# Expert stage: block table, index-list addressing, loop waits on the sync and GpSimd queues, and the end-of-stage wait

A Trainium2 kernel in raw Bass, reviewed for correctness before it was run.

## The reference

~~~python
import jax, jax.numpy as jnp
from jax import lax
import numpy as np
D_MODEL = 1024
BATCH = 1
SEQ = 128
DEPTH = 1
DEC_BATCH = 1
DEC_SEQ = 512
PAST_LEN = 128
GRID_W = 64
N_BRANCH = 4
BRANCH_WIDTH = D_MODEL // 4
FT_GROUPS = 4
FT_GROUP = BRANCH_WIDTH // FT_GROUPS
RW_HEAD = 64
RW_HEADS = BRANCH_WIDTH // RW_HEAD
RW_LORA_W = 32
RW_LORA_A = 32
RW_LORA_G = 64
RW_GN_EPS = 64e-5
GLA_HEADS = 4
GLA_DV = BRANCH_WIDTH // GLA_HEADS
GLA_DK = GLA_DV // 2
GLA_KEY_WIDTH = GLA_HEADS * GLA_DK
GLA_RANK = 16
GLA_TAU = 16.0
GLA_CHUNK = 64
CONV_W = 3
N_EXPERTS = 64
EXPERT_FF = 256
SHARED_FF = 256
TOP_K = 8
N_GROUPS = 8
TOPK_GROUPS = 4
ROUTED_SCALE = 2.5
MOE_BLOCK = 128
NORM_EPS = 1e-6
IN_SIZES = (BRANCH_WIDTH,
            BRANCH_WIDTH, BRANCH_WIDTH, BRANCH_WIDTH,
            2 * RW_LORA_W, 2 * RW_LORA_A, RW_LORA_G,
            GLA_KEY_WIDTH, GLA_KEY_WIDTH, BRANCH_WIDTH,
            2 * GLA_RANK, BRANCH_WIDTH,
            BRANCH_WIDTH, BRANCH_WIDTH, BRANCH_WIDTH,
            N_BRANCH * D_MODEL)
IN_WIDTH = sum(IN_SIZES)
kernel_name = 'hybrid_fourier_rwkv7_gla_conv_moe_dit_step'
def rmsnorm(x, g):
    xf = x.astype(jnp.float32)
    y = xf * lax.rsqrt(jnp.mean(xf * xf, axis=-1, keepdims=True) + NORM_EPS)
    return (y * g).astype(x.dtype)
def swiglu(x, w_gate, w_up, w_down):
    return (jax.nn.silu(x @ w_gate) * (x @ w_up)) @ w_down
def ada_modulation(cvec, w_mod, b_mod):
    m = jax.nn.silu(cvec) @ w_mod + b_mod
    return jnp.split(m[:, None, :], 6, axis=-1)
def fourier_mixer(u, grid):
    B, L, _ = u.shape
    uf = u.astype(jnp.float32).reshape(B, L, FT_GROUPS, FT_GROUP)
    if grid:
        rows = L // GRID_W
        y = jnp.fft.fftn(uf.reshape(B, rows, GRID_W, FT_GROUPS, FT_GROUP), axes=(1, 2, 4), norm='ortho').real
    else:
        y = jnp.fft.fftn(uf, axes=(1, 3), norm='ortho').real
    return y.reshape(B, L, BRANCH_WIDTH)
def rwkv7_scan(r, w, k, v, a, b, s0):
    def step(S, xs):
        rt, wt, kt, vt, at, bt = xs
        sa = jnp.einsum('bhvk,bhk->bhv', S, at)
        S = S * wt[:, :, None, :] + sa[..., None] * bt[:, :, None, :] + vt[..., None] * kt[:, :, None, :]
        return S, jnp.einsum('bhvk,bhk->bhv', S, rt)
    xs = tuple(jnp.swapaxes(t, 0, 1) for t in (r, w, k, v, a, b))
    s_final, y = lax.scan(step, s0, xs)
    return jnp.swapaxes(y, 0, 1), s_final
def rwkv7_mixer(r, k, v, w_dn, a_dn, g_dn, p, s0):
    B, L, _ = r.shape
    f32 = jnp.float32
    heads = lambda t: t.reshape(B, L, RW_HEADS, RW_HEAD)
    r, k, v = r.astype(f32), k.astype(f32), v.astype(f32)
    w_dn = w_dn.astype(f32).reshape(B, L, 2, RW_LORA_W)
    a_dn = a_dn.astype(f32).reshape(B, L, 2, RW_LORA_A)
    kk = heads(k * p['rw_k_k'])
    kk = kk / jnp.maximum(jnp.sqrt(jnp.sum(kk * kk, axis=-1, keepdims=True)), 1e-12)
    rh, vh = heads(r), heads(v)
    ys, bonus, finals = [], [], []
    for d in range(2):
        log_w = -jax.nn.softplus(-(p['rw_w0'][d] + jnp.tanh(w_dn[:, :, d]) @ p['rw_w_up'][d])) - 0.5
        decay = heads(jnp.exp(-jnp.exp(log_w)))
        a = jax.nn.sigmoid(p['rw_a0'][d] + a_dn[:, :, d] @ p['rw_a_up'][d])
        kd = heads(k * (1.0 + (a - 1.0) * p['rw_k_a']))
        seq = (rh, decay, kd, vh, -kk, kk * heads(a))
        if d == 1:
            seq = tuple(jnp.flip(t, axis=1) for t in seq)
        y, s_final = rwkv7_scan(*seq, s0[:, d])
        ys.append(jnp.flip(y, axis=1) if d == 1 else y)
        bonus.append(jnp.sum(rh * kd * p['rw_r_k'], axis=-1, keepdims=True) * vh)
        finals.append(s_final)
    y = ys[0] + ys[1]
    mu = jnp.mean(y, axis=-1, keepdims=True)
    var = jnp.mean(jnp.square(y - mu), axis=-1, keepdims=True)
    y = ((y - mu) * lax.rsqrt(var + RW_GN_EPS)).reshape(B, L, BRANCH_WIDTH) * p['rw_ln_w'] + p['rw_ln_b']
    y = y + (bonus[0] + bonus[1]).reshape(B, L, BRANCH_WIDTH)
    g = jax.nn.sigmoid(g_dn.astype(f32)) @ p['rw_g_up']
    return y * g, jnp.stack(finals, axis=1)
def to_chunks(t):
    B, L, H, X = t.shape
    return jnp.transpose(t.reshape(B, L // GLA_CHUNK, GLA_CHUNK, H, X), (1, 0, 3, 2, 4))
def gla_chunked(q, k, v, log_a, s0):
    B, L, H, _ = q.shape
    qc, kc, vc, lc = to_chunks(q), to_chunks(k), to_chunks(v), to_chunks(log_a)
    b = jnp.cumsum(lc, axis=3)
    causal = jnp.tril(jnp.ones((GLA_CHUNK, GLA_CHUNK), dtype=bool))
    rel = jnp.where(causal[:, :, None], b[..., :, None, :] - b[..., None, :, :], -jnp.inf)
    scores = jnp.einsum('nbhik,nbhjk,nbhijk->nbhij', qc, kc, jnp.exp(rel))
    o_intra = jnp.einsum('nbhij,nbhjv->nbhiv', scores, vc)
    b_last = b[..., -1:, :]
    q_dec = qc * jnp.exp(b)
    k_dec = kc * jnp.exp(b_last - b)
    chunk_decay = jnp.exp(b_last[..., 0, :])
    def step(S, xs):
        qd, kd, vv, cd = xs
        o = jnp.einsum('bhik,bhkv->bhiv', qd, S)
        S = S * cd[..., None] + jnp.einsum('bhjk,bhjv->bhkv', kd, vv)
        return S, o
    s_final, o_inter = lax.scan(step, s0, (q_dec, k_dec, vc, chunk_decay))
    o = o_intra + o_inter
    return jnp.transpose(o, (1, 0, 3, 2, 4)).reshape(B, L, H, -1), s_final
def gla_mixer(q, k, v, a_dn, g, p, s0):
    B, L, _ = q.shape
    f32 = jnp.float32
    q = q.astype(f32).reshape(B, L, GLA_HEADS, GLA_DK) * (GLA_DK ** -0.5)
    k = k.astype(f32).reshape(B, L, GLA_HEADS, GLA_DK)
    v = v.astype(f32).reshape(B, L, GLA_HEADS, GLA_DV)
    a_dn = a_dn.astype(f32).reshape(B, L, 2, GLA_RANK)
    outs, finals = [], []
    for d in range(2):
        log_a = jax.nn.log_sigmoid(a_dn[:, :, d] @ p['gla_a_up'][d] + p['gla_a_b'][d]) / GLA_TAU
        seq = (q, k, v, log_a.reshape(B, L, GLA_HEADS, GLA_DK))
        if d == 1:
            seq = tuple(jnp.flip(t, axis=1) for t in seq)
        o, s_final = gla_chunked(*seq, s0[:, d])
        outs.append(jnp.flip(o, axis=1) if d == 1 else o)
        finals.append(s_final)
    o = outs[0] + outs[1]
    o = o * lax.rsqrt(jnp.mean(o * o, axis=-1, keepdims=True) + NORM_EPS)
    o = o.reshape(B, L, BRANCH_WIDTH) * p['gla_norm'] * jax.nn.silu(g.astype(f32))
    return o, jnp.stack(finals, axis=1)
def short_conv_mixer(b, c, x, w):
    z = c * x
    zp = jnp.pad(z, ((0, 0), (1, 1), (0, 0)))
    return b * (w[0] * zp[:, :-2] + w[1] * zp[:, 1:-1] + w[2] * zp[:, 2:])
def token_mixing(h, p, s_rwkv, s_gla, grid):
    B, L, _ = h.shape
    cuts = np.cumsum(IN_SIZES)[:-1].tolist()
    (ft_u, rw_r, rw_k, rw_v, rw_wd, rw_ad, rw_gd,
     gl_q, gl_k, gl_v, gl_ad, gl_g,
     sc_b, sc_c, sc_x, merge_logits) = jnp.split(h @ p['w_in'], cuts, axis=-1)
    y_ft = fourier_mixer(ft_u, grid)
    y_rw, fin_rwkv = rwkv7_mixer(rw_r, rw_k, rw_v, rw_wd, rw_ad, rw_gd, p, s_rwkv)
    y_gl, fin_gla = gla_mixer(gl_q, gl_k, gl_v, gl_ad, gl_g, p, s_gla)
    y_sc = short_conv_mixer(sc_b, sc_c, sc_x, p['conv_w'])
    branches = jnp.stack([t.astype(h.dtype) for t in (y_ft, y_rw, y_gl, y_sc)], axis=2)
    proj = jnp.einsum('blnc,ncd->blnd', branches, p['w_branch'])
    gates = jax.nn.sigmoid(merge_logits.reshape(B, L, N_BRANCH, D_MODEL))
    merged = jnp.sum(gates * proj, axis=2)
    return merged @ p['w_out'], fin_rwkv, fin_gla
def routed_experts(t, idx, gate, wg, wu, wd):
    T, K = idx.shape
    D = t.shape[-1]
    A = T * K
    flat_e = idx.reshape(A)
    order = jnp.argsort(flat_e)
    e_sorted = flat_e[order]
    counts = jnp.bincount(flat_e, length=N_EXPERTS)
    starts = jnp.cumsum(counts) - counts
    padded = (counts + MOE_BLOCK - 1) // MOE_BLOCK * MOE_BLOCK
    pad_end = jnp.cumsum(padded)
    pad_start = pad_end - padded
    slot = pad_start[e_sorted] + (jnp.arange(A) - starts[e_sorted])
    n_blocks = -(-A // MOE_BLOCK) + N_EXPERTS
    P = n_blocks * MOE_BLOCK
    slot_tok = jnp.full((P,), T, jnp.int32).at[slot].set((order // K).astype(jnp.int32))
    slot_gate = jnp.zeros((P,), t.dtype).at[slot].set(gate.reshape(A)[order])
    blk_expert = jnp.minimum(jnp.searchsorted(pad_end, jnp.arange(n_blocks) * MOE_BLOCK, side='right'), N_EXPERTS - 1)
    t_pad = jnp.concatenate([t, jnp.zeros((1, D), t.dtype)], axis=0)
    def block(args):
        tok, g, e = args
        xb = t_pad[tok]
        hb = jax.nn.silu(xb @ wg[e]) * (xb @ wu[e])
        return (hb @ wd[e]) * g[:, None]
    yb = lax.map(block, (slot_tok.reshape(n_blocks, MOE_BLOCK), slot_gate.reshape(n_blocks, MOE_BLOCK), blk_expert))
    out = jnp.zeros((T + 1, D), yb.dtype).at[slot_tok].add(yb.reshape(P, D))
    return out[:T]
def moe_ffn(h, p):
    B, L, D = h.shape
    t = h.reshape(B * L, D)
    T = t.shape[0]
    scores = jax.nn.sigmoid((t @ p['w_router']).astype(jnp.float32))
    sel = scores + p['b_router'].astype(jnp.float32)
    grp_score = jnp.sum(lax.top_k(sel.reshape(T, N_GROUPS, N_EXPERTS // N_GROUPS), 2)[0], axis=-1)
    _, top_g = lax.top_k(grp_score, TOPK_GROUPS)
    gmask = jnp.sum(jax.nn.one_hot(top_g, N_GROUPS, dtype=jnp.float32), axis=1) > 0
    emask = jnp.repeat(gmask, N_EXPERTS // N_GROUPS, axis=-1)
    _, idx = lax.top_k(jnp.where(emask, sel, -jnp.inf), TOP_K)
    w = jnp.take_along_axis(scores, idx, axis=-1)
    w = w / jnp.sum(w, axis=-1, keepdims=True) * ROUTED_SCALE
    routed = routed_experts(t, idx, w.astype(t.dtype), p['we_gate'], p['we_up'], p['we_down'])
    shared = swiglu(t, p['ws_gate'], p['ws_up'], p['ws_down'])
    return (routed + shared).reshape(B, L, D)
def trunk_layer(x, mods, p, s_rwkv, s_gla, grid):
    shift_a, scale_a, gate_a, shift_f, scale_f, gate_f = mods
    h = rmsnorm(x, p['g_norm_mix']) * (1.0 + scale_a) + shift_a
    mix, fin_rwkv, fin_gla = token_mixing(h, p, s_rwkv, s_gla, grid)
    x = x + (gate_a * mix).astype(x.dtype)
    h = rmsnorm(x, p['g_norm_ffn']) * (1.0 + scale_f) + shift_f
    x = x + (gate_f * moe_ffn(h, p)).astype(x.dtype)
    return x, fin_rwkv, fin_gla
def setup_inputs(seed: int = 0) -> dict:
    key = jax.random.key(seed)
    ks = iter(jax.random.split(key, 48))
    nrm = lambda shape, s: jax.random.normal(next(ks), shape, jnp.float32) * s
    D = D_MODEL
    BW = BRANCH_WIDTH
    return {
        'x_prompt': nrm((BATCH, SEQ, D), 1.0),
        'x_sample': nrm((DEC_BATCH, DEC_SEQ, D), 1.0),
        'state_rwkv': nrm((DEC_BATCH, DEPTH, 2, RW_HEADS, RW_HEAD, RW_HEAD), 0.1),
        'state_gla': nrm((DEC_BATCH, DEPTH, 2, GLA_HEADS, GLA_DK, GLA_DV), 0.1),
        'c': nrm((DEC_BATCH, D), 1.0),
        'c_ctx': nrm((D,), 1.0),
        'w_mod': nrm((DEPTH, D, 6 * D), 0.5 * D ** -0.5),
        'b_mod': nrm((DEPTH, 6 * D), 0.02),
        'g_norm_mix': 1.0 + nrm((DEPTH, D), 0.05),
        'g_norm_ffn': 1.0 + nrm((DEPTH, D), 0.05),
        'w_in': nrm((DEPTH, D, IN_WIDTH), D ** -0.5),
        'rw_w0': nrm((DEPTH, 2, BW), 0.5),
        'rw_w_up': nrm((DEPTH, 2, RW_LORA_W, BW), RW_LORA_W ** -0.5),
        'rw_a0': nrm((DEPTH, 2, BW), 0.5),
        'rw_a_up': nrm((DEPTH, 2, RW_LORA_A, BW), RW_LORA_A ** -0.5),
        'rw_g_up': nrm((DEPTH, RW_LORA_G, BW), RW_LORA_G ** -0.5),
        'rw_k_k': 0.85 + nrm((DEPTH, BW), 0.05),
        'rw_k_a': 1.0 + nrm((DEPTH, BW), 0.05),
        'rw_r_k': nrm((DEPTH, RW_HEADS, RW_HEAD), 0.1),
        'rw_ln_w': 1.0 + nrm((DEPTH, BW), 0.05),
        'rw_ln_b': nrm((DEPTH, BW), 0.02),
        'gla_a_up': nrm((DEPTH, 2, GLA_RANK, GLA_KEY_WIDTH), GLA_RANK ** -0.5),
        'gla_a_b': nrm((DEPTH, 2, GLA_KEY_WIDTH), 0.5),
        'gla_norm': 1.0 + nrm((DEPTH, BW), 0.05),
        'conv_w': nrm((DEPTH, CONV_W, BW), 0.5),
        'w_branch': nrm((DEPTH, N_BRANCH, BW, D), BW ** -0.5),
        'w_out': nrm((DEPTH, D, D), D ** -0.5),
        'w_router': nrm((DEPTH, D, N_EXPERTS), D ** -0.5),
        'b_router': nrm((DEPTH, N_EXPERTS), 0.01),
        'we_gate': nrm((DEPTH, N_EXPERTS, D, EXPERT_FF), D ** -0.5),
        'we_up': nrm((DEPTH, N_EXPERTS, D, EXPERT_FF), D ** -0.5),
        'we_down': nrm((DEPTH, N_EXPERTS, EXPERT_FF, D), EXPERT_FF ** -0.5),
        'ws_gate': nrm((DEPTH, D, SHARED_FF), D ** -0.5),
        'ws_up': nrm((DEPTH, D, SHARED_FF), D ** -0.5),
        'ws_down': nrm((DEPTH, SHARED_FF, D), SHARED_FF ** -0.5),
        'g_final': 1.0 + nrm((D,), 0.05),
    }
def reference(x_prompt, x_sample, state_rwkv, state_gla, c, c_ctx,
              w_mod, b_mod, g_norm_mix, g_norm_ffn, w_in,
              rw_w0, rw_w_up, rw_a0, rw_a_up, rw_g_up, rw_k_k, rw_k_a, rw_r_k, rw_ln_w, rw_ln_b,
              gla_a_up, gla_a_b, gla_norm, conv_w, w_branch, w_out,
              w_router, b_router, we_gate, we_up, we_down, ws_gate, ws_up, ws_down, g_final):
    f32 = jnp.float32
    layers = [dict(w_mod=w_mod[l], b_mod=b_mod[l], g_norm_mix=g_norm_mix[l], g_norm_ffn=g_norm_ffn[l],
                   w_in=w_in[l], rw_w0=rw_w0[l], rw_w_up=rw_w_up[l], rw_a0=rw_a0[l], rw_a_up=rw_a_up[l],
                   rw_g_up=rw_g_up[l], rw_k_k=rw_k_k[l], rw_k_a=rw_k_a[l], rw_r_k=rw_r_k[l],
                   rw_ln_w=rw_ln_w[l], rw_ln_b=rw_ln_b[l], gla_a_up=gla_a_up[l], gla_a_b=gla_a_b[l],
                   gla_norm=gla_norm[l], conv_w=conv_w[l], w_branch=w_branch[l], w_out=w_out[l],
                   w_router=w_router[l], b_router=b_router[l], we_gate=we_gate[l], we_up=we_up[l],
                   we_down=we_down[l], ws_gate=ws_gate[l], ws_up=ws_up[l], ws_down=ws_down[l])
              for l in range(DEPTH)]
    B = x_prompt.shape[0]
    zero_rwkv = jnp.zeros((B, 2, RW_HEADS, RW_HEAD, RW_HEAD), f32)
    zero_gla = jnp.zeros((B, 2, GLA_HEADS, GLA_DK, GLA_DV), f32)
    h = x_prompt
    ctx_rwkv, ctx_gla = [], []
    for l in range(DEPTH):
        p = layers[l]
        mods = ada_modulation(c_ctx[None, :], p['w_mod'], p['b_mod'])
        h, fin_rwkv, fin_gla = trunk_layer(h, mods, p, zero_rwkv, zero_gla, False)
        ctx_rwkv.append(fin_rwkv)
        ctx_gla.append(fin_gla)
    y_prompt = rmsnorm(h, g_final)
    new_state_rwkv = jnp.stack(ctx_rwkv, axis=1)
    new_state_gla = jnp.stack(ctx_gla, axis=1)
    z = x_sample
    for l in range(DEPTH):
        p = layers[l]
        mods = ada_modulation(c, p['w_mod'], p['b_mod'])
        z, _, _ = trunk_layer(z, mods, p, state_rwkv[:, l].astype(f32), state_gla[:, l].astype(f32), True)
    y_sample = rmsnorm(z, g_final)
    return (y_prompt, y_sample, new_state_rwkv, new_state_gla)
_drawn_inputs = setup_inputs
def setup_inputs(seed=0):
    import zlib
    import numpy as np
    out = dict(_drawn_inputs(seed))
    spreads = {}
    factors = {'state_rwkv': 33.621,
     'state_gla': 36.167,
     'rw_k_k': 32.534,
     'rw_ln_w': 3.079,
     'rw_ln_b': 14.486,
     'gla_norm': 2.875}
    for name, (base, spread) in spreads.items():
        noise = np.random.default_rng([zlib.crc32(name.encode()), seed]).standard_normal(out[name].shape)
        drawn = base * np.exp(spread * noise) if base else spread * noise
        out[name] = __import__('jax').numpy.asarray(drawn.astype(out[name].dtype))
    for name, factor in factors.items():
        out[name] = (out[name] * factor).astype(out[name].dtype)
    return out
~~~

## The kernel before

This version passed the check below.

Parts that the change does not touch are left out, as marked.

~~~python
from contextlib import ExitStack
import numpy as np
import concourse.bass as bass
from concourse import mybir
F32, U32, I32 = mybir.dt.float32, mybir.dt.uint32, mybir.dt.int32
ALU = mybir.AluOpType
ACT = mybir.ActivationFunctionType
AX = mybir.AxisListType
P = 128
D = 1024
KD = D // P
T_LAT, T_CTX = 512, 128
T = T_LAT + T_CTX
NT = T // P
CTX = NT - 1
BW = 256
NB = 4
EPS = 1e-6
(U_, R_, K_, V_, WA, GDGA, GQ, GK, GV, GG, SB_, SC_, SX) = (0, 2, 4, 6, 8, 9, 10, 11, 12, 14, 16, 18, 20)
N_MIX = 22
GA = 64
(W0, A0, KK, KA, RK, LNW, LNB, GAB, GNORM, CONV) = (0, 4, 8, 10, 12, 14, 16, 18, 20, 22)
N_VEC = 28
LEVELS = (1, 2, 4, 8, 16, 32, 64)
(IDENT, HEADS, LT, GT, LE, GE, LEV_F, LEV_B) = (0, 1, 2, 3, 4, 5, 6, 13)
(ONES, GBLK, C_END) = (20, 21, 23)
class Chain:
    def __init__(self, eng, sem):
        self.eng, self.sem, self.base, self.k = eng, sem, 0, 0
    def link(self, ins):
        ins.then_inc(self.sem, 1)
        self.k += 1
        self.eng.wait_ge(self.sem, self.base + self.k)
    def laps(self, n, per):
        return _Laps(self, n, per)
# ... lines 36 to 54 left out
class Tools:
# ... lines 56 to 64 left out
    def sb(self, name, shape, dt=F32):
        return self.ctx.enter_context(self.nc.sbuf_tensor(name, shape, dt, allow_name_mangling=True))
    def ps(self, name, shape):
        return self.ctx.enter_context(self.nc.psum_tensor(name, shape, F32, allow_name_mangling=True))
    def sem(self, name):
        self.used.append(self.nc.alloc_semaphore(f"{self.stage}_{name}"))
# ... lines 71 to 75 left out
def modulate_and_norm(nc, m):
    RING = 3
    N_COL = 6 * D // 512
    with Tools(nc, "modulate_and_norm") as a:
# ... lines 80 to 104 left out
        with nc.Block() as block:
# ... lines 106 to 140 left out
            def _(dve):
# ... lines 142 to 149 left out
                with dve.Fori(0, N_COL // RING) as i:
                    for b in range(RING):
                        dve.wait_ge(mod_mm[b], i + 1)
                        dve.tensor_add(flat_rows[:, bass.ds((i * RING + b) * 512, 512)], ps_mod[:, b, :],
                                       b_row[:, bass.ds((i * RING + b) * 512, 512)]).then_inc(mod_added[b], 1)
                for b in range(RING):
                    dve.wait_ge(mod_added[b], N_COL // RING)
# ... lines 157 to 455 left out
def rwkv_scan(nc, m, r):
    NL = len(LEVELS) - 1
    H = 4
# ... lines 459 to 461 left out
    with Tools(nc, "rwkv_scan") as a:
# ... lines 463 to 481 left out
        with nc.Block() as block:
# ... lines 483 to 517 left out
            def _(pe):
# ... lines 519 to 521 left out
                def scores(d, bank, half, lhs, rhs, t):
                    for h in range(H):
                        at = half * 256 + (h // 2) * P
                        mm = pe.matmul(ps[d][:, bank + h % 2, at:at + P], head(d, lhs, h, t), head(d, rhs, h, t),
                                       start=True, stop=True)
                    return mm
# ... lines 528 to 532 left out
                for s in range(NT):
                    for d in range(2):
                        t = tile_of[d][s]
                        pe.wait_ge(sc_set[d], s + 1)
                        pe.wait_ge(y_out[d], s)
                        scores(d, 0, 0, r.at, r.bt, t)
                        scores(d, 0, 1, r.bt, r.at, t).then_inc(sc_mm[d], 1)
                        pe.wait_ge(X_upd[d], NL * s)
                        pe.wait_ge(S0_out[d], 1)
                        pe.wait_ge(u_out[d], s)
                        pe.wait_ge(u_set[d], s)
                        scores(d, 2, 0, r.kt, r.at, t)
                        scores(d, 2, 1, r.bt, r.rt, t).then_inc(m_mm[d], 1)
                    for d in range(2):
# ... lines 547 to 572 left out
                    for d in range(2):
                        t = tile_of[d][s]
                        for c in range(2):
                            for h in (2 * c, 2 * c + 1):
                                pe.matmul(ps[d][:, 3, 64 * h:64 * h + 64], MT[d][:, h, :],
                                          r.vtok[:, t, 64 * h:64 * h + 64], start=(h % 2 == 0), stop=False)
                            mm = pe.matmul(pair(d, 3)[:, c, :], r.at[d][:, c, t * P:(t + 1) * P], Sc[d][:, c, :],
                                           start=False, stop=True)
                        mm.then_inc(R_mm[d], 1)
# ... lines 582 to 588 left out
                    for d in range(2):
# ... lines 590 to 599 left out
                        for c in range(2):
                            out = pair(d, 1)[:, c, :]
                            pe.matmul(out, Sc[d][:, c, :], r.rt[d][:, c, t * P:(t + 1) * P], start=True, stop=False)
                            for h in (2 * c, 2 * c + 1):
                                pe.matmul(out, r.vpad[:, t, h, :], QK[d][:, h, :], start=False, stop=False)
                                mm = pe.matmul(out, Upad[d][:, h, :], QB[d][:, h, :], start=False,
                                               stop=(h % 2 == 1))
                        mm.then_inc(y_mm[d], 1)
                for d in range(2):
                    for c in range(2):
# ... lines 610 to 612 left out
            def _(act):
# ... lines 614 to 616 left out
                for s in range(NT):
# ... lines 618 to 629 left out
                    for d in range(2):
                        t = tile_of[d][s]
                        act.wait_ge(y_mm[d], s + 1)
                        act.activation(r.y[d][:, :, t * P:(t + 1) * P], pair(d, 1), ACT.Copy).then_inc(y_out[d], 1)
                for d in range(2):
# ... lines 635 to 637 left out
            def _(dve):
# ... lines 639 to 642 left out
                for s in range(NT):
                    for d in range(2):
# ... lines 645 to 651 left out
                        dve.wait_ge(m_mm[d], s + 1)
                        dve.wait_ge(y_mm[d], s)
                        dve.copy_predicated(split(MT[d][:]), many(cs(strict[d])), bank2(d, 2, 0))
                        dve.copy_predicated(split(QB[d][:]), many(cs(causal[d])), bank2(d, 2, 1)
# ... lines 656 to 673 left out
                    for d in range(2):
                        dve.wait_ge(S_mm[d], s + 1)
                        dve.wait_ge(y_mm[d], s + 1)
                        t = tile_of[d][s]
                        wide = lambda t: r.mid[d][:, :, t:t + 1].to_broadcast([P, 2, P])
# ... lines 679 to 723 left out
def rwkv(nc, m):
    spare = lambda lo, n: m.proj[:, lo:lo + n, :].rearrange("p a t -> p (a t)")
    with Tools(nc, "rwkv") as a:
        two = lambda n, shape: [a.sb(f"{n}{d}", shape) for d in range(2)]
        r = Stage()
        r.rt, r.kt, r.at, r.bt = (two(n, [P, 2, T]) for n in ("rt", "kt", "at", "bt"))
        r.mid = two("mid", [P, 2, NT])
        rwkv_prepare(nc, m, r)
# ... lines 732 to 754 left out
def zero_pads(nc, a, pad):
    cleared = a.sem("pads_cleared")
    with nc.Block() as block:
        @block.gpsimd
# ... lines 759 to 761 left out
def gla_prepare(nc, m, r):
    with Tools(nc, "gla_prepare") as a:
# ... lines 764 to 770 left out
        with nc.Block() as block:
# ... lines 772 to 804 left out
            def _(dve):
# ... lines 806 to 808 left out
                for d in range(2):
# ... lines 810 to 814 left out
                    ch.link(dve.tensor_copy(r.end[d][:], tiles(b[:])[:, :, P - 1]))
                    whole = tiles(b[:])[:, :, P - 1:P].to_broadcast([P, NT, P])
                    if d == 0:
                        ch.link(dve.tensor_copy(r.cum[0][:], b[:]))
                        dve.tensor_sub(tiles(tail[:]), whole, tiles(b[:])).then_inc(cum, 1)
                    else:
                        ch.link(dve.tensor_sub(tail[:], b[:], x[:]))
                        dve.tensor_sub(tiles(r.cum[1][:]), whole, tiles(tail[:])).then_inc(cum, 1)
                    dve.wait_ge(exps, d + 1)
                    dve.tensor_mul(r.qd[d][:], r.q[:], e1[:])
                    dve.tensor_mul(r.kd[d][:], m.proj[:, GK, :], e2[:]).then_inc(prods, 1)
def gla_scores(nc, m, r):
    H = 4
    cs = lambda n: m.const[:, n * P:(n + 1) * P]
    rounds = [(None, d) for d in range(2)] + [(li, d) for li in range(len(LEVELS)) for d in range(2)]
    with Tools(nc, "gla_scores") as a:
# ... lines 831 to 835 left out
        with nc.Block() as block:
# ... lines 837 to 854 left out
            def _(dve):
                def start(n):
# ... lines 857 to 861 left out
                    c = r.cum[d][:].rearrange("p (n w) -> p n w", w=2 * h)
                    at = h - 1 if d == 0 else h
                    dve.tensor_sub(diff[n % 2][:].rearrange("p (n w) -> p n w", w=2 * h), c,
                                   c[:, :, at:at + 1].to_broadcast([P, T // (2 * h), 2 * h])).then_inc(from_mid, 1)
                def copy(n):
                    li, d = rounds[n]
# ... lines 868 to 904 left out
def gla_scan(nc, m, r):
    tile_of = ((CTX, 0, 1, 2, 3), (CTX, 3, 2, 1, 0))
    with Tools(nc, "gla_scan") as a:
# ... lines 908 to 911 left out
        ps_S = [a.ps(f"ps_gS{d}", [P, BW]) for d in range(2)]
        sem2 = lambda n: [a.sem(f"{n}_{d}") for d in range(2)]
        o_mm, S_mm, S_set, o_out, ctx_ok = (sem2(n) for n in ("go_mm", "gS_mm", "gS_set", "go_out", "gctx"))
        zeroed, states_in, states_out, chain = a.sems("gs_zeroed", "gstates_in", "gstates_out", "gs_chain")
# ... lines 916 to 1033 left out
def merge_branches(nc, m):
    with Tools(nc, "merge_branches") as a:
        hT = a.sb("hT_back", [P, KD, T])
        w = a.sb("w_merge_tiles", [P, 2, (KD + 2) * P])
        gate = a.sb("merge_gate", [P, 2, T])
        part = a.sb("merge_part", [P, 2, T])
        acc = a.sb("merge_acc", [P, T])
        ps_l = a.ps("ps_logit", [P, 2, 1024])
        ps_p = a.ps("ps_proj", [P, 2, 1024])
        hT_in, w_in = a.sem("hT_in"), a.ring("wm_in", 2)
        done, gated, multiplied = a.ring("wm_done", 2), a.ring("wm_gate", 2), a.ring("wm_mul", 2)
        chain = a.sem("wm_chain")
        with nc.Block() as block:
            @block.sync
            def _(sp):
                sp.dma_start(hT[:], m.hT_dram).then_inc(hT_in, 16)
                with sp.Fori(0, KD * NB // 2) as i:
                    for b in range(2):
                        sp.wait_ge(done[b], i)
                        sp.dma_start(w[:, b, :], m.w_merge[bass.ds(2 * i + b, 1)].rearrange("a p n -> (a p) n")
                                     ).then_inc(w_in[b], 16)
            @block.tensor
            def _(pe):
                pe.wait_ge(hT_in, 16)
                with pe.Fori(0, KD) as i:
                    for n in range(NB):
                        b, lap = n % 2, 2 * i + n // 2
                        pe.wait_ge(w_in[b], 16 * lap + 16)
                        pe.wait_ge(multiplied[b], lap)
                        for k in range(KD):
                            for lo, hi in ((0, 512), (512, T)):
# ... lines 1065 to 1072 left out
            def _(act):
                with act.Fori(0, KD) as i:
                    for n in range(NB):
                        b, lap = n % 2, 2 * i + n // 2
                        act.wait_ge(done[b], lap + 1)
                        act.wait_ge(multiplied[b], lap)
                        act.activation(gate[:, b, :], ps_l[:, b, 0:T], ACT.Sigmoid).then_inc(gated[b], 1)
            @block.vector
            def _(dve):
                ch = Chain(dve, chain)
                with ch.laps(KD, 4) as i:
                    for n in range(NB):
                        b, lap = n % 2, 2 * i + n // 2
                        dve.wait_ge(gated[b], lap + 1)
                        dve.tensor_mul(part[:, b, :], gate[:, b, :], ps_p[:, b, 0:T]).then_inc(multiplied[b], 1)
                        dve.wait_ge(multiplied[b], lap + 1)
                        if n == 0:
                            ch.link(dve.tensor_copy(acc[:], part[:, b, :]))
                        elif n < NB - 1:
                            ch.link(dve.tensor_add(acc[:], acc[:], part[:, b, :]))
                        else:
                            ch.link(dve.tensor_add(m.merged[:, bass.ds(i, 1), :].rearrange("p a t -> p (a t)"),
                                                   acc[:], part[:, b, :]))
N_EXP, N_GRP, TOP_K, TOP_G, FF = 64, 8, 8, 4, 256
MAX_BLOCKS = N_EXP + T * TOP_K // P
TAB = 3
def group(t):
    return 0 if t == CTX else 1
def output_and_route(nc, m):
    with Tools(nc, "output_and_route") as a:
# ... lines 1103 to 1126 left out
        cnt, nb, end, base, tmp = (a.sb(n, [P, N_EXP]) for n in ("cnt", "nblk", "end", "basee", "tmpe"))
        col = a.sb("col_e", [P, 8])
        tab = a.sb("tab", [P, TAB], I32)
        ps_mix, ps_t, ps_r = a.ps("ps_mix", [P, D]), a.ps("ps_t2", [P, D]), a.ps("ps_r", [P, 512])
        ps_gu, ps_y = a.ps("ps_gu", [P, 2 * FF]), a.ps("ps_y", [P, D])
        (w_in, r_in, mix_mm, mix_out, sq_ok, ms_ok, rms_ok, h2_ok, h2_store, turned, h2T_ok, r_mm, r_out, gu_mm, sig_ok,
         hs_ok, hs_turned, hsT_ok, y_mm, y_out, m_ok, pos_mm, pos_ok, zeroed, list_zero, addr_ok, scattered, cnt_mm,
         tab_ok, tab_store, tab_in, e_chain) = a.sems(*(f"e_{n}" for n in (
            "w_in", "r_in", "mix_mm", "mix_out", "sq_ok", "ms_ok", "rms_ok", "h2_ok", "h2_store", "turned", "h2T_ok", "r_mm",
            "r_out", "gu_mm", "sig_ok", "hs_ok", "hs_turned", "hsT_ok", "y_mm", "y_out", "m_ok", "pos_mm", "pos_ok",
            "zeroed", "list_zero", "addr_ok", "scattered", "cnt_mm", "tab_ok", "tab_store", "tab_in", "chain")))
        iota_e, iota_p = rc[:, 0:N_EXP], rc[:, N_EXP:N_EXP + 1]
        ident, ones, before = (m.const[:, n * P:(n + 1) * P] for n in (IDENT, ONES, LT))
        row = lambda ap, n: ap.unsqueeze(1).to_broadcast([P, n, ap.shape[1]])
        with nc.Block() as block:
# ... lines 1142 to 1168 left out
            def _(pool):
                pool.memset(zero_u[:], 0).then_inc(zeroed, 1)
                pool.wait_ge(zeroed, 1)
                pool.dma_start(m.list_dram.rearrange("(p n) a -> p (n a)", p=P), zero_u[:]).then_inc(list_zero, 16)
                pool.wait_ge(list_zero, 16)
                for t in range(NT):
                    pool.wait_ge(addr_ok, t + 1)
                    for j in range(TOP_K):
                        pool.indirect_dma_start(
                            m.list_dram, bass.IndirectOffsetOnAxis(ap=addr_u[:, t, j:j + 1], axis=0),
                            tok_u[:, t:t + 1], None).then_inc(scattered, 16)
                        pool.wait_ge(scattered, 16 * (t * TOP_K + j + 1))
            @block.tensor
            def _(pe):
# ... lines 1183 to 1195 left out
                def route(t):
# ... lines 1197 to 1203 left out
                    for k in range(KD):
                        mm = pe.matmul(ps_gu[:], h2T[:, t % 2, k, :], w_gu[:, k, :],
                                       start=(k == 0), stop=(k == KD - 1))
                    mm.then_inc(gu_mm, 1)
                def place(t):
                    pe.wait_ge(m_ok, t + 1)
# ... lines 1210 to 1213 left out
                def down(t):
# ... lines 1215 to 1221 left out
                    for n in range(2):
                        for k in range(2):
                            mm = pe.matmul(ps_y[:, n * 512:(n + 1) * 512], hsT[:, t % 2, k * P:(k + 1) * P],
                                           w_dn[:, k, n * 512:(n + 1) * 512], start=(k == 0), stop=(k == 1))
                    mm.then_inc(y_mm, 1)
                pe.wait_ge(w_in, 16 * 9)
                mix(0)
# ... lines 1229 to 1243 left out
            def _(act):
                for t in range(NT + 1):
                    if t < NT:
# ... lines 1247 to 1254 left out
                        act.activation(score[:, t, :], ps_r[:, 0:N_EXP], ACT.Sigmoid).then_inc(r_out, 1)
                        act.wait_ge(gu_mm, t + 1)
                        act.wait_ge(hs_ok, t)
                        act.activation(sg[:], ps_gu[:, 0:FF], ACT.Sigmoid).then_inc(sig_ok, 1)
                    if t >= 1:
                        u = t - 1
                        act.wait_ge(hs_turned, u + 1)
                        act.activation(hsT[:, u % 2, :], ps_t[:, 0:FF], ACT.Copy).then_inc(hsT_ok, 1)
                        act.wait_ge(y_mm, u + 1)
                        act.activation(m.acc[:, u, :], ps_y[:], ACT.Copy).then_inc(y_out, 1)
            @block.vector
            def _(dve):
# ... lines 1267 to 1318 left out
                    ch.link(dve.tensor_reduce(wsum[:], m.weight[:, t, :], AX.X, ALU.add))
                    ch.link(dve.reciprocal(wsum[:], wsum[:]))
                    ch.link(dve.tensor_scalar(m.weight[:, t, :], m.weight[:, t, :], wsum[:], 2.5, ALU.mult, ALU.mult))
                def places(t):
                    dve.wait_ge(pos_mm, t + 1)
                    dve.tensor_copy(pos_in[:], ps_r[:, 128:128 + N_EXP]).then_inc(pos_ok, 1)
                    dve.wait_ge(pos_ok, t + 1)
                    ch.link(dve.tensor_mul(wide[:], eq[:, t], row(pos_in[:], TOP_K)))
                    ch.link(dve.tensor_reduce(pos8[:, t, :], wide[:], AX.X, ALU.add))
                    ch.link(dve.scalar_tensor_tensor(out=addr[:, t, :], in0=idx_e[:, t, :], scalar=float(T),
                                                     in1=pos8[:, t, :], op0=ALU.mult, op1=ALU.add))
                    dve.tensor_copy(addr_u[:, t, :], addr[:, t, :]).then_inc(addr_ok, 1)
                dve.wait_ge(w_in, 16 * 9)
                norm(0)
                dve.wait_ge(r_in, 16 * 6)
                ch.link(dve.tensor_copy(tok_u[:], rc[:, N_EXP + 1:N_EXP + 1 + NT]))
                for t in range(NT):
                    if t + 1 < NT:
                        norm(t + 1)
                    choose(t)
                    silu(t)
                    places(t)
                dve.wait_ge(cnt_mm, 1)
                ch.link(dve.tensor_copy(cnt[:], ps_r[:, 0:N_EXP]))
                ch.link(dve.tensor_scalar(nb[:], cnt[:], 0.0, None, ALU.is_gt))
                for b in range(1, NT):
                    ch.link(dve.scalar_tensor_tensor(out=nb[:], in0=cnt[:], scalar=float(P * b), in1=nb[:],
                                                     op0=ALU.is_gt, op1=ALU.add))
                ch.link(dve.tensor_tensor_scan(end[:], ones[:, 0:N_EXP], nb[:], 0.0, ALU.mult, ALU.add))
                ch.link(dve.tensor_sub(base[:], end[:], nb[:]))
                ch.link(dve.tensor_scalar(tmp[:], end[:], iota_p, None, ALU.is_le))
                ch.link(dve.tensor_reduce(col[:, 0:1], tmp[:], AX.X, ALU.add))
                ch.link(dve.tensor_scalar(col[:, 0:1], col[:, 0:1], float(N_EXP - 1), None, ALU.min))
                ch.link(dve.tensor_scalar(tmp[:], iota_e, col[:, 0:1], None, ALU.is_equal))
                ch.link(dve.tensor_mul(tmp[:], tmp[:], base[:]))
                ch.link(dve.tensor_reduce(col[:, 1:2], tmp[:], AX.X, ALU.add))
                ch.link(dve.tensor_sub(col[:, 1:2], iota_p, col[:, 1:2]))
                ch.link(dve.tensor_scalar(col[:, 1:2], col[:, 1:2], 0.0, float(NT - 1), ALU.max, ALU.min))
                ch.link(dve.tensor_scalar(col[:, 3:4], col[:, 1:2], float(P), None, ALU.mult))
                ch.link(dve.scalar_tensor_tensor(out=col[:, 1:2], in0=col[:, 0:1], scalar=float(T),
                                                 in1=col[:, 3:4], op0=ALU.mult, op1=ALU.add))
                ch.link(dve.tensor_scalar(tmp[:], iota_e, 2.0, end[:, N_EXP - 1:N_EXP], ALU.mult, ALU.is_lt))
                ch.link(dve.tensor_reduce(col[:, 2:3], tmp[:], AX.X, ALU.add))
                ch.link(dve.tensor_copy(m.laps[:], col[:, 2:3]))
                ch.link(dve.tensor_tensor_scan(end[:], ones[:, 0:N_EXP], cnt[:], 0.0, ALU.mult, ALU.add))
                ch.link(dve.tensor_sub(base[:], end[:], cnt[:]))
                ch.link(dve.tensor_scalar(tmp[:], iota_e, col[:, 0:1], None, ALU.is_equal))
                ch.link(dve.tensor_mul(tmp[:], tmp[:], base[:]))
                ch.link(dve.tensor_reduce(col[:, 2:3], tmp[:], AX.X, ALU.add))
                ch.link(dve.scalar_tensor_tensor(out=col[:, 2:3], in0=col[:, 3:4], scalar=1.0, in1=col[:, 2:3],
                                                 op0=ALU.mult, op1=ALU.add))
                dve.tensor_copy(tab[:], col[:, 0:TAB]).then_inc(tab_ok, 1)
                for t in range(NT):
                    ch.link(dve.tensor_mul(wide[:], eq[:, t], row(base[:], TOP_K)))
                    ch.link(dve.tensor_reduce(addr[:, t, :], wide[:], AX.X, ALU.add))
                    ch.link(dve.tensor_add(addr[:, t, :], addr[:, t, :], pos8[:, t, :]))
                ch.link(dve.tensor_copy(m.y_row[:], addr[:]))
def experts(nc, m):
    with Tools(nc, "experts") as a:
        w_gu = a.sb("we_gu", [P, 2, KD, 2 * FF])
        w_dn = a.sb("we_dn", [P, 2, 2, D])
        idx = a.sb("idx_b", [P, 2, 1], U32)
        xg = a.sb("xg", [P, 2, D])
        xT = a.sb("xgT", [P, 2, KD, P])
        sg, hs, hsT = a.sb("sg_b", [P, 2, FF]), a.sb("hs_b", [P, 2, FF]), a.sb("hsT_b", [P, 2, FF])
        y = a.sb("y_b", [P, 2, D])
        ps_x = a.ps("ps_x", [P, 2, D])
        ps_gu = a.ps("ps_gu_b", [P, 2, 2 * FF])
        ps_y = a.ps("ps_y_b", [P, D])
        (gu_in, dn_in, idx_in, gathered, turned, xT_ok, gu_mm, sig_ok, mul_ok, hs_ok, hs_turned, hsT_ok, y_mm, y_ok,
         y_store) = (a.ring(f"b_{n}", 2) for n in (
            "gu_in", "dn_in", "idx_in", "gathered", "turned", "xT_ok", "gu_mm", "sig_ok", "mul_ok", "hs_ok",
            "hs_turned", "hsT_ok", "y_mm", "y_ok", "y_store"))
        laps = lambda eng: eng.value_load(m.laps[0:1, 0:1], min_val=1, max_val=MAX_BLOCKS // 2)
        ident = m.const[:, 0:P]
        def wait_in_loop(eng, sem, value):
            eng.wait_ge(sem, value)
            eng.wait_ge(sem, 0)
        with nc.Block() as block:
            @block.sync
            def _(sp):
                n = laps(sp)
                def entry(blk, c, top):
                    return sp.value_load(m.table[0:1, bass.ds(TAB * blk + c, 1)], min_val=0, max_val=top)
                def load_idx(b, blk, lap):
                    at = entry(blk, 1, N_EXP * T - P)
                    wait_in_loop(sp, gathered[b], 16 * lap)
                    sp.dma_start(idx[:, b, :], m.list_dram[bass.ds(at, P), :]).then_inc(idx_in[b], 16)
                for b in range(2):
                    load_idx(b, b, 0)
                with sp.Fori(0, n) as i:
                    for b in range(2):
                        e = entry(2 * i + b, 0, N_EXP - 1)
                        w = lambda ap: ap[0][bass.ds(e, 1)]
                        wait_in_loop(sp, gu_mm[b], i)
                        sp.dma_start(w_gu[:, b, :, 0:FF], w(m.we_gate).rearrange("a (p k) n -> p (a k) n", k=KD)
                                     ).then_inc(gu_in[b], 16)
                        sp.dma_start(w_gu[:, b, :, FF:], w(m.we_up).rearrange("a (p k) n -> p (a k) n", k=KD)
                                     ).then_inc(gu_in[b], 16)
                        wait_in_loop(sp, y_mm[b], i)
                        sp.dma_start(w_dn[:, b], w(m.we_down).rearrange("a (k p) n -> p (a k) n", p=P)
                                     ).then_inc(dn_in[b], 16)
                        load_idx(b, 2 * i + 2 + b, i + 1)
            @block.gpsimd
            def _(pool):
                n = laps(pool)
                def gather(b, lap):
                    wait_in_loop(pool, idx_in[b], 16 * lap + 16)
                    pool.indirect_dma_start(xg[:, b, :], None, m.h2_dram,
                                            bass.IndirectOffsetOnAxis(ap=idx[:, b, :], axis=0)
                                            ).then_inc(gathered[b], 16)
                for b in range(2):
                    gather(b, 0)
                with pool.Fori(0, n) as i:
                    for b in range(2):
                        pool.wait_ge(turned[b], i + 1)
                        gather(b, i + 1)
                    for b in range(2):
                        at = pool.value_load(m.table[0:1, bass.ds(TAB * (2 * i + b) + 2, 1)], min_val=0,
                                             max_val=T * TOP_K + T - P)
                        pool.wait_ge(y_store[1 - b], 16 * (i + b))
                        wait_in_loop(pool, y_ok[b], i + 1)
                        pool.dma_start(m.y_dram[bass.ds(at, P), :], y[:, b, :]).then_inc(y_store[b], 16)
                for b in range(2):
                    pool.wait_ge(gathered[b], 16 * n + 16)
                    wait_in_loop(pool, y_store[b], 16 * n)
                pool.memset(m.stores_done[:], 0.0)
            @block.tensor
            def _(pe):
                n = laps(pe)
                with pe.Fori(0, n) as i:
                    for b in range(2):
                        pe.wait_ge(gathered[b], 16 * i + 16)
                        pe.wait_ge(hsT_ok[b], i)
                        for k in range(KD):
                            mm = pe.transpose(ps_x[:, b, k * P:(k + 1) * P], xg[:, b, k::KD], ident)
                        mm.then_inc(turned[b], 1)
                    for b in range(2):
                        pe.wait_ge(xT_ok[b], i + 1)
                        pe.wait_ge(gu_in[b], 32 * i + 32)
                        pe.wait_ge(hs_ok[b], i)
                        for k in range(KD):
                            mm = pe.matmul(ps_gu[:, b, :], xT[:, b, k, :], w_gu[:, b, k, :],
                                           start=(k == 0), stop=(k == KD - 1))
                        mm.then_inc(gu_mm[b], 1)
                    for b in range(2):
                        pe.wait_ge(hs_ok[b], i + 1)
                        for k in range(2):
                            mm = pe.transpose(ps_x[:, b, k * P:(k + 1) * P], hs[:, b, k * P:(k + 1) * P], ident)
                        mm.then_inc(hs_turned[b], 1)
                        pe.wait_ge(hsT_ok[b], i + 1)
                        pe.wait_ge(dn_in[b], 16 * i + 16)
                        pe.wait_ge(y_ok[1 - b], i + b)
                        for c in range(2):
                            for k in range(2):
                                mm = pe.matmul(ps_y[:, c * 512:(c + 1) * 512], hsT[:, b, k * P:(k + 1) * P],
                                               w_dn[:, b, k, c * 512:(c + 1) * 512], start=(k == 0), stop=(k == 1))
                        mm.then_inc(y_mm[b], 1)
            @block.scalar
            def _(act):
                n = laps(act)
                with act.Fori(0, n) as i:
                    for b in range(2):
                        act.wait_ge(turned[b], i + 1)
                        act.activation(xT[:, b].rearrange("p k t -> p (k t)"), ps_x[:, b, :], ACT.Copy
                                       ).then_inc(xT_ok[b], 1)
                    for b in range(2):
                        act.wait_ge(gu_mm[b], i + 1)
                        act.activation(sg[:, b, :], ps_gu[:, b, 0:FF], ACT.Sigmoid).then_inc(sig_ok[b], 1)
                    for b in range(2):
# ... lines 1489 to 1491 left out
            def _(dve):
                n = laps(dve)
                with dve.Fori(0, n) as i:
# ... lines 1495 to 1499 left out
                    for b in range(2):
                        dve.wait_ge(y_mm[b], i + 1)
                        dve.wait_ge(y_store[b], 16 * i)
                        dve.tensor_copy(y[:, b, :], ps_y[:]).then_inc(y_ok[b], 1)
def combine(nc, m):
    RING = 6
    with Tools(nc, "combine") as a:
# ... lines 1507 to 1514 left out
        with nc.Block() as block:
# ... lines 1516 to 1528 left out
            def _(pool):
                for n in range(NT * TOP_K):
# ... lines 1531 to 1533 left out
                    pool.indirect_dma_start(rows[:, n % RING, :], None, m.y_dram[0:T * TOP_K, :],
                                            bass.IndirectOffsetOnAxis(ap=m.y_row[:, t, j:j + 1], axis=0)
                                            ).then_inc(got[n % RING], 16)
            @block.scalar
# ... lines 1538 to 1541 left out
                    act.wait_ge(ms_ok, t + 1)
                    act.activation(rms[:, t:t + 1], ss[:, t:t + 1], ACT.Sqrt).then_inc(rms_ok, 1)
            @block.vector
            def _(dve):
                ch = Chain(dve, chain)
                dve.wait_ge(vec_in, 48)
                for t in range(NT):
                    acc = m.acc[:, t, :]
                    for j in range(TOP_K):
                        n = t * TOP_K + j
                        dve.wait_ge(got[n % RING], 16 * (n // RING + 1))
                        dve.scalar_tensor_tensor(out=acc, in0=rows[:, n % RING, :], scalar=m.weight[:, t, j:j + 1],
                                                 in1=acc, op0=ALU.mult, op1=ALU.add).then_inc(used, 1)
                        dve.wait_ge(used, n + 1)
                    ch.link(dve.tensor_mul(acc, acc, gate[:, group(t), :]))
                    dve.tensor_add(m.x[:, t, :], m.x[:, t, :], acc).then_inc(x_ok, 1)
                    dve.wait_ge(sq_ok, t + 1)
                    dve.tensor_scalar(ss[:, t:t + 1], ss[:, t:t + 1], 1.0 / D, EPS, ALU.mult, ALU.add
                                      ).then_inc(ms_ok, 1)
                    dve.wait_ge(rms_ok, t + 1)
                    ch.link(dve.reciprocal(rms[:, t:t + 1], rms[:, t:t + 1]))
                    if t >= 2:
                        dve.wait_ge(out_store, 16 * (t - 1))
                    dve.scalar_tensor_tensor(out=out[:, t % 2, :], in0=m.x[:, t, :], scalar=rms[:, t:t + 1],
                                             in1=gf[:], op0=ALU.mult, op1=ALU.mult).then_inc(out_ok, 1)
def trunk_kernel(nc, **dram):
    m = Stage()
    for name, ap in dram.items():
        m.__dict__[name] = ap
    scratch = lambda name, shape, dt=F32: nc.dram_tensor(name, shape, dt, kind="Internal").ap()
    m.mod_dram = scratch("mod_dram", [2, 6, D])
    m.hT_dram = scratch("hT_dram", [P, KD, T])
    m.h2_dram = scratch("h2_dram", [T, D])
    m.list_dram = scratch("list_dram", [N_EXP * T, 1], U32)
    m.tab_dram = scratch("tab_dram", [P, TAB], I32)
    m.y_dram = scratch("y_dram", [T * TOP_K + T, D])
    with Tools(nc, "trunk_kernel") as whole:
        m.const = whole.sb("const", [P, C_END * P])
        m.vec = whole.sb("vec", [P, N_VEC])
        m.stores_done = whole.sb("stores_done", [P, 1])
        with ExitStack() as branch_life:
            with Tools(nc, "trunk_kernel") as a:
                m.hT = a.sb("hT", [P, KD, T])
                modulate_and_norm(nc, m)
                m.proj = branch_life.enter_context(nc.sbuf_tensor("proj", [P, N_MIX, T], F32, side="right"))
                project_in(nc, m)
            m.branch = branch_life.enter_context(nc.sbuf_tensor("branch", [P, 2 * NB, T], F32, side="right"))
            fourier_and_conv(nc, m)
            rwkv(nc, m)
            gla(nc, m)
            m.merged = whole.sb("merged", [P, KD, T])
            merge_branches(nc, m)
        m.x = whole.sb("x", [P, NT, D])
        m.acc = whole.sb("acc", [P, NT, D])
        m.weight = whole.sb("weight", [P, NT, TOP_K])
        m.y_row = whole.sb("y_row", [P, NT, TOP_K], U32)
        m.laps = whole.sb("laps", [P, 1], I32)
        m.table = whole.sb("table", [1, TAB * P], I32)
        output_and_route(nc, m)
        experts(nc, m)
        combine(nc, m)
def constants():
    i, j = np.meshgrid(np.arange(P), np.arange(P), indexing="ij")
    blocks = [i == j, i // 64 == j // 64, i < j, i > j, i <= j, i >= j]
    for h in LEVELS:
        blocks.append((i // (2 * h) == j // (2 * h)) & (i % (2 * h) < h) & (j % (2 * h) >= h))
    for h in LEVELS:
        blocks.append((i // (2 * h) == j // (2 * h)) & (i % (2 * h) >= h) & (j % (2 * h) < h))
    blocks.append(i >= 0)
    for half in range(2):
        blocks.append(i // 32 == (j + P * half) // 64)
    out = np.concatenate([b.astype(np.float32) for b in blocks], axis=1)
    assert out.shape[1] == C_END * P
    return out
def fourier_constants():
    k = np.arange(64)
    one = np.exp(-2j * np.pi * np.outer(k, k) / 64)
    ch = np.kron(np.eye(2), one)
    channel = np.concatenate([ch.real, -ch.imag], axis=1)
# ... lines 1621 to 1626 left out
def pack_inputs(v):
# ... lines 1628 to 1635 left out
    merge = np.concatenate([merge, branch], axis=3).reshape(KD * NB, P, (KD + 2) * P)
    col = lambda a: a.reshape(-1, P).T
    vectors = np.concatenate([col(v[n][0]) for n in (
        "rw_w0", "rw_a0", "rw_k_k", "rw_k_a", "rw_r_k", "rw_ln_w", "rw_ln_b", "gla_a_b", "gla_norm", "conv_w")], axis=1)
    cond = np.stack([v["c_ctx"].reshape(P, KD), v["c"].reshape(P, KD)], axis=2)
# ... lines 1641 to 1647 left out
_INS = ["x_prompt", "x_sample", "state_rwkv", "state_gla", "w_mod", "b_mod", "g_norm_mix", "g_norm_ffn",
        "rw_g_up", "gla_a_up", "w_out", "w_router", "b_router", "we_gate", "we_up", "we_down",
        "ws_gate", "ws_up", "ws_down", "g_final"]
_OUTS = [("y_prompt", (1, T_CTX, D)), ("y_sample", (1, T_LAT, D)), ("new_rwkv", (1, 1, 2, 4, 64, 64)),
         ("new_gla", (1, 1, 2, 4, 32, 64))]
def kernel(**inputs):
# ... lines 1654 to 1662 left out
    dram = {name: nc.dram_tensor(name, a.shape, mybir.dt.from_np(a.dtype), kind="ExternalInput").ap()
            for name, a in arrays.items()}
    for name, shape in _OUTS:
        dram[name] = nc.dram_tensor(name, shape, F32, kind="ExternalOutput").ap()
# ... lines 1667 to 1670 left out
~~~

## The change

The block table now stores the block's part number within its expert, 0 to 4, in place of a ready-made list offset. The sync queue reads expert and part, and addresses the token list through a four-dimensional view with two dynamic indices. The paired wait helper gives way to single `wait_ge` calls, and the GpSimd gather gets a tiny `tensor_add` between its wait and the indirect DMA. The closing memset on `stores_done` goes, leaving the two final waits to end the GpSimd program.

~~~diff
--- before.py
+++ after.py
@@ -1354,10 +1354,8 @@
                 ch.link(dve.tensor_reduce(col[:, 1:2], tmp[:], AX.X, ALU.add))
                 ch.link(dve.tensor_sub(col[:, 1:2], iota_p, col[:, 1:2]))
                 ch.link(dve.tensor_scalar(col[:, 1:2], col[:, 1:2], 0.0, float(NT - 1), ALU.max, ALU.min))
                 ch.link(dve.tensor_scalar(col[:, 3:4], col[:, 1:2], float(P), None, ALU.mult))
-                ch.link(dve.scalar_tensor_tensor(out=col[:, 1:2], in0=col[:, 0:1], scalar=float(T),
-                                                 in1=col[:, 3:4], op0=ALU.mult, op1=ALU.add))
                 ch.link(dve.tensor_scalar(tmp[:], iota_e, 2.0, end[:, N_EXP - 1:N_EXP], ALU.mult, ALU.is_lt))
                 ch.link(dve.tensor_reduce(col[:, 2:3], tmp[:], AX.X, ALU.add))
                 ch.link(dve.tensor_copy(m.laps[:], col[:, 2:3]))
                 ch.link(dve.tensor_tensor_scan(end[:], ones[:, 0:N_EXP], cnt[:], 0.0, ALU.mult, ALU.add))
@@ -1390,41 +1388,44 @@
             "gu_in", "dn_in", "idx_in", "gathered", "turned", "xT_ok", "gu_mm", "sig_ok", "mul_ok", "hs_ok",
             "hs_turned", "hsT_ok", "y_mm", "y_ok", "y_store"))
         laps = lambda eng: eng.value_load(m.laps[0:1, 0:1], min_val=1, max_val=MAX_BLOCKS // 2)
         ident = m.const[:, 0:P]
-        def wait_in_loop(eng, sem, value):
-            eng.wait_ge(sem, value)
-            eng.wait_ge(sem, 0)
+        lists = m.list_dram.rearrange("(e b p) c -> e b p c", e=N_EXP, p=P)
+        tick, tick_set = a.sb("tick", [P, 1]), a.sem("tick_set")
         with nc.Block() as block:
             @block.sync
             def _(sp):
                 n = laps(sp)
                 def entry(blk, c, top):
                     return sp.value_load(m.table[0:1, bass.ds(TAB * blk + c, 1)], min_val=0, max_val=top)
                 def load_idx(b, blk, lap):
-                    at = entry(blk, 1, N_EXP * T - P)
-                    wait_in_loop(sp, gathered[b], 16 * lap)
-                    sp.dma_start(idx[:, b, :], m.list_dram[bass.ds(at, P), :]).then_inc(idx_in[b], 16)
+                    e, part = entry(blk, 0, N_EXP - 1), entry(blk, 1, NT - 1)
+                    sp.wait_ge(gathered[b], 16 * lap)
+                    sp.dma_start(idx[:, b, :], lists[bass.ds(e, 1), bass.ds(part, 1)].rearrange("a b p c -> (a b p) c")
+                                 ).then_inc(idx_in[b], 16)
                 for b in range(2):
                     load_idx(b, b, 0)
                 with sp.Fori(0, n) as i:
                     for b in range(2):
                         e = entry(2 * i + b, 0, N_EXP - 1)
                         w = lambda ap: ap[0][bass.ds(e, 1)]
-                        wait_in_loop(sp, gu_mm[b], i)
+                        sp.wait_ge(gu_mm[b], i)
                         sp.dma_start(w_gu[:, b, :, 0:FF], w(m.we_gate).rearrange("a (p k) n -> p (a k) n", k=KD)
                                      ).then_inc(gu_in[b], 16)
                         sp.dma_start(w_gu[:, b, :, FF:], w(m.we_up).rearrange("a (p k) n -> p (a k) n", k=KD)
                                      ).then_inc(gu_in[b], 16)
-                        wait_in_loop(sp, y_mm[b], i)
+                        sp.wait_ge(y_mm[b], i)
                         sp.dma_start(w_dn[:, b], w(m.we_down).rearrange("a (k p) n -> p (a k) n", p=P)
                                      ).then_inc(dn_in[b], 16)
                         load_idx(b, 2 * i + 2 + b, i + 1)
             @block.gpsimd
             def _(pool):
+                pool.memset(m.zero[:], 0.0).then_inc(tick_set, 1)
+                pool.wait_ge(tick_set, 1)
                 n = laps(pool)
                 def gather(b, lap):
-                    wait_in_loop(pool, idx_in[b], 16 * lap + 16)
+                    pool.wait_ge(idx_in[b], 16 * lap + 16)
+                    pool.tensor_add(tick[:], m.zero[:], m.zero[:])
                     pool.indirect_dma_start(xg[:, b, :], None, m.h2_dram,
                                             bass.IndirectOffsetOnAxis(ap=idx[:, b, :], axis=0)
                                             ).then_inc(gathered[b], 16)
                 for b in range(2):
@@ -1436,14 +1437,13 @@
                     for b in range(2):
                         at = pool.value_load(m.table[0:1, bass.ds(TAB * (2 * i + b) + 2, 1)], min_val=0,
                                              max_val=T * TOP_K + T - P)
                         pool.wait_ge(y_store[1 - b], 16 * (i + b))
-                        wait_in_loop(pool, y_ok[b], i + 1)
+                        pool.wait_ge(y_ok[b], i + 1)
                         pool.dma_start(m.y_dram[bass.ds(at, P), :], y[:, b, :]).then_inc(y_store[b], 16)
                 for b in range(2):
                     pool.wait_ge(gathered[b], 16 * n + 16)
-                    wait_in_loop(pool, y_store[b], 16 * n)
-                pool.memset(m.stores_done[:], 0.0)
+                    pool.wait_ge(y_store[b], 16 * n)
             @block.tensor
             def _(pe):
                 n = laps(pe)
                 with pe.Fori(0, n) as i:
@@ -1577,9 +1577,9 @@
     m.y_dram = scratch("y_dram", [T * TOP_K + T, D])
     with Tools(nc, "trunk_kernel") as whole:
         m.const = whole.sb("const", [P, C_END * P])
         m.vec = whole.sb("vec", [P, N_VEC])
-        m.stores_done = whole.sb("stores_done", [P, 1])
+        m.zero = whole.sb("zero", [P, 1])
         with ExitStack() as branch_life:
             with Tools(nc, "trunk_kernel") as a:
                 m.hT = a.sb("hT", [P, KD, T])
                 modulate_and_norm(nc, m)
~~~

## The check

The check is the build for the chip, then a run in the instruction-level simulator with its race detector on. The run must end, and the outputs must be finite and agree with the reference within bounds. The ways it can end:

A. it passes
B. a data race: two accesses to the same memory (SBUF, PSUM or DRAM) that nothing orders, a PSUM bank conflict among them
C. a semaphore race: a wait that different increments can meet, or an increment or clear that is not ordered with a wait and can change what the wait sees
D. deadlock or hang: instructions wait on each other for ever, whether the build finds the cycle, the simulator stops, or the run times out
E. NaN or inf turns up in an output or on the way
F. wrong values: finite, but they differ from the reference by more than the check allows
G. a read of memory that was never written or still holds another tile's data, or an access out of bounds
H. the build refuses the kernel: no space, an operand or instruction that the hardware rules do not allow, or a check of the builder such as low-precision accumulation
I. the chip stops the program with an error

## The review, before the run

**Table and list address.** Dropping the `scalar_tensor_tensor` leaves `col[:, 1:2]` as the clamped part, 0 to `NT - 1` = 4. `col[:, 3:4]` still holds part × 128 and still feeds column 2, so the `y_dram` row is unchanged. Nothing shown reads column 1 except `load_idx`.

`list_dram` is `[40960, 1]`, and the view is `[64, 5, 128, 1]`. The offset is e·640 + part·128, the same number as before. Its largest element is 63·640 + 4·128 + 127 = 40959, which is in bounds. The merge `"a b p c -> (a b p) c"` joins two size-1 dims to p, much as `"a p n -> (a p) n"` does elsewhere.

Two dynamic indices in one access pattern are new in the code shown. They sum two register terms, so the remaining risk there is in the build.

**Prefetch past the end.** The last `load_idx` uses block 2n+1. With n ≤ 52 that is 105, below the table's 128 rows. Expert and part are clamped for every row, so the `value_load` bounds hold.

**Sync queue waits.** `wait_in_loop` added only a wait for zero, which orders nothing. A register-valued wait directly before a dynamically addressed DMA already works in `merge_branches`: `sp.wait_ge(done[b], i)`.
- `idx` is rewritten after `gathered[b]` ≥ 16·lap.
- `w_gu` is rewritten after `gu_mm[b]` ≥ i.
- `w_dn` is rewritten after `y_mm[b]` ≥ i.

All three thresholds are as before.

**Gather.** `idx_in[b]` gets one increment of 16 in the prologue and one per trip. `gather(b, lap)` waits for 16·lap + 16, so the last wait, 16n + 16, is met exactly. `xg[:, b]` is overwritten only after `turned[b]` ≥ i + 1.

The new `tensor_add` sits between the wait and the indirect DMA. If the wait is carried by the add, the DMA must still follow it in the GpSimd queue. The Trainium skill's "GPSIMD Engine Reference" makes Q7 cores the generators of these descriptors, and "TensorE: Matmul & The Clock Gate" calls the GpSimd queue strict FIFO. A detector that treated DMA issue as separate from the engine would report a race on `idx`.

**`tick` and `m.zero`.** `m.zero` is written once, and `pool.wait_ge(tick_set, 1)` orders that write before every add. This closes the read-after-write across the loop.

`tick` is written 2n + 2 times by GpSimd with no semaphore between writes. It is never read, every write covers the same partitions, and every value is 0. This is same-engine write-after-write. The passing code already relies on in-order completion within an engine: `dve.tensor_mul(r.qd[d][:], ...)` has no increment, and the next instruction's `prods` covers it. That evidence comes from VectorE, so GpSimd is inferred. `tick` is four bytes per partition, so space is no concern.

**Output stores.** `y_store[1 - b]` ≥ 16·(i + b) still serialises the overlapping `y_dram` writes. `y_ok[b]` ≥ i + 1 still precedes the store that reads `y`. VectorE still waits on `y_store[b]` ≥ 16·i before reusing the slot.

**End of stage.** Both rings are waited to their totals: `gathered[b]` to 16n + 16 and `y_store[b]` to 16n. The removed memset touched a buffer nobody read. The GpSimd program of `output_and_route` also ends on a wait, `pool.wait_ge(scattered, ...)`, before the next stage reads `list_dram`, so a trailing wait already carries such an ordering. Here the value is in a register, which is the only difference.

**PSUM, PE, ScalarE and numerics.** The change does not touch the tensor, scalar and vector programs in `experts`. Integer values stay small and exact in fp32.

The place that deserves least trust is `pool.tensor_add(tick[:], m.zero[:], m.zero[:])` in `gather`: its unsynchronised rewrites, and its role in carrying the wait to the DMA. Next is the doubly dynamic list slice.

Chances: A 0.67, B 0.14, C 0.03, D 0.03, E 0.01, F 0.02, G 0.02, H 0.07, I 0.01.

Forecast: A.

## The result

The version failed with a data race.

~~~text
RaceCondition: Single-core race (core 0)
WRITE(tick_6233) without proper synchronization with prior op WRITE(tick_6233) which is Pool instruction #167, but this WRITE is only synchronized with Pool instructions through #166.
Prior Instruction I-6463 :  PL TensorTensor wait:S[experts_b_idx_in0]>=16 out=[dt.float32@tick_6233_set:[[1, 128], [1, 1]]] in=[dt.float32@zero_51_set:[[1, 128], [1, 1]], dt.float32@zero_51_set:[[1, 128], [1, 1]]] op=AluOpType.add 
Current Instruction I-6468 :  PL TensorTensor wait:S[experts_b_idx_in1]>=16 out=[dt.float32@tick_6233_set:[[1, 128], [1, 1]]] in=[dt.float32@zero_51_set:[[1, 128], [1, 1]], dt.float32@zero_51_set:[[1, 128], [1, 1]]] op=AluOpType.add 
~~~

## The repair

A later version passed the same check. Against the failing version:

~~~diff
--- before.py
+++ after.py
@@ -1414,23 +1414,23 @@
                         sp.dma_start(w_gu[:, b, :, FF:], w(m.we_up).rearrange("a (p k) n -> p (a k) n", k=KD)
                                      ).then_inc(gu_in[b], 16)
                         sp.wait_ge(y_mm[b], i)
                         sp.dma_start(w_dn[:, b], w(m.we_down).rearrange("a (k p) n -> p (a k) n", p=P)
                                      ).then_inc(dn_in[b], 16)
                         load_idx(b, 2 * i + 2 + b, i + 1)
             @block.gpsimd
             def _(pool):
                 pool.memset(m.zero[:], 0.0).then_inc(tick_set, 1)
-                pool.wait_ge(tick_set, 1)
                 n = laps(pool)
                 def gather(b, lap):
+                    pool.wait_ge(tick_set, 1 + 2 * lap + b)
                     pool.wait_ge(idx_in[b], 16 * lap + 16)
-                    pool.tensor_add(tick[:], m.zero[:], m.zero[:])
+                    pool.tensor_add(tick[:], m.zero[:], m.zero[:]).then_inc(tick_set, 1)
                     pool.indirect_dma_start(xg[:, b, :], None, m.h2_dram,
                                             bass.IndirectOffsetOnAxis(ap=idx[:, b, :], axis=0)
                                             ).then_inc(gathered[b], 16)
                 for b in range(2):
                     gather(b, 0)
                 with pool.Fori(0, n) as i:
                     for b in range(2):
                         pool.wait_ge(turned[b], i + 1)
                         gather(b, i + 1)
~~~

## Why

**The lines.** `gather` gained `pool.tensor_add(tick[:], m.zero[:], m.zero[:])` with no `then_inc`. Every call writes the same `tick` tile. The only use of `tick_set` is the memset's increment and `pool.wait_ge(tick_set, 1)`, and both come before the first add.

**How the message arises.** The thresholds place the two instructions. The wait is `idx_in[b]` ≥ 16·lap + 16, and the loop calls `gather(b, i + 1)`, so its thresholds start at 32. A threshold of 16 on `idx_in0` is therefore `gather(0, 0)`, and 16 on `idx_in1` is `gather(1, 0)`, both before the loop.

Between these two adds the GpSimd queue issues one indirect DMA and takes one wait, on `idx_in[1]`. That semaphore is raised by the sync queue's load of `idx[:, 1, :]`. In the prologue this load waits only for `gathered[1]` ≥ 0, so it says nothing about the first add. No semaphore records that the first add has finished, and the detector did not accept GpSimd queue order in its place.

It reports that the second write is "only synchronized with Pool instructions through #166", while the first write is #167. The memset waited for through `tick_set` fits #166; the message does not name that instruction.

**The loop.** By reading, the calls inside the loop have the same gap (not run). For example, `gather(1, i + 1)` comes after the add of `gather(0, i + 1)`. Its waits on `turned[1]` and `idx_in[1]` lead back to gathers of earlier laps, but not to `gather(0, i + 1)`.

**The repair.** The add now ends in `.then_inc(tick_set, 1)`, and each call begins with `pool.wait_ge(tick_set, 1 + 2 * lap + b)`. The counts meet exactly:
- The memset raises `tick_set` to 1.
- `gather(0, 0)` waits for 1 and raises it to 2.
- `gather(1, 0)` waits for 2 and raises it to 3.
- `gather(0, 1)` waits for 3, and `gather(1, 1)` for 4.

Each add thus waits for the memset and for every earlier add. The increment and the wait work only together. The standalone `pool.wait_ge(tick_set, 1)` could go because the first call's threshold is already 1, which also covers the reads of `m.zero`.

**Cure or silence.** The ordering is real. It guards nothing that a result depends on: `tick` is never read in the code shown, and every write stores 0 + 0. The repair satisfies the rule and changes no value.

**Not involved.** The two-index `lists` view, the part number in table column 1, the single waits in place of `wait_in_loop`, and the removed `stores_done` memset all remain in the passing version. So does the indirect DMA directly after the add, with no wait between them.

**Not settled.** The run stopped at this pair, so it shows nothing of later pairs. The evidence also does not show whether, or why, an engine instruction was needed between the wait and the DMA.

## On a chip

Only the checker appears to object. The Trainium skill's "GPSIMD Engine Reference" says each core serves the same 16 partitions of every instruction and starts the next one after finishing its share, so both writes to a byte come from one core. The code writes zero each time and never reads `tick`, so neither order could change a result; no run on a chip is shown.

## The review in hindsight

The review found the place, naming the `tensor_add` and "its unsynchronised rewrites" as least trusted, and gave B 0.14, yet it forecast A.

The step that went wrong is the inference drawn from this: "The passing code already relies on in-order completion within an engine: `dve.tensor_mul(r.qd[d][:], ...)` has no increment, and the next instruction's `prods` covers it." Those two instructions write different buffers, `r.qd[d]` and `r.kd[d]`. They suggest that a later increment can stand for an earlier instruction. They do not show that the same bytes may be written twice with no semaphore between, and after the adds on `tick` the GpSimd program's only increments come from DMAs, none from an engine instruction.

The closer patterns pointed the other way. `Chain.link` increments and waits after each VectorE instruction it wraps. `combine` waits with `dve.wait_ge(used, n + 1)` after each accumulation of a gathered row into `acc`. The changed code itself waits on the GpSimd queue for its own memset.

The remarks "never read" and "every value is 0" bear on the result. The check asks whether two writes are ordered, whatever their values.

The safe findings on the list address, the counts, the stores and the end of the stage hold up, since those lines remain in the passing version.

## What to carry to other kernels

When a change adds a dummy or scratch write that runs more than once, check the second write against the first, even on one engine and even if nobody reads the tile. The race detector here rejected two GpSimd writes of the same bytes with no completion semaphore between them. Give the write an increment, make the next one wait for it, and count the thresholds through prologue and loop. A precedent in passing code counts only if it touches the same bytes twice in the same way on the same engine.
